# A change to a kernel

A Trainium2 kernel in raw Bass. Each change is traced through the code before it is run; then its result is given, and at the end why.

## The inputs

From the reference program:

~~~python
D_MODEL = 2048
BATCH = 1
SEQ = 256
DEPTH = 1
CHUNK = 64
EPS = 1e-6
NEG_INF = -1e30
D_MIX = D_MODEL
SSD_HEADS = 16
SSD_HEAD_DIM = (D_MIX // 2) // SSD_HEADS
D_SSD = SSD_HEADS * SSD_HEAD_DIM
SSD_GROUPS = 2
D_STATE = 128
CONV_WIDTH = 4
CONV_DIM = D_SSD + 2 * SSD_GROUPS * D_STATE
ATT_HEADS = 16
ATT_KV_HEADS = 2
ATT_HEAD_DIM = (D_MIX - D_SSD) // ATT_HEADS
D_ATT = ATT_HEADS * ATT_HEAD_DIM
D_KV = ATT_KV_HEADS * ATT_HEAD_DIM
WINDOW = 128
WINDOW_CHUNKS = WINDOW // CHUNK
IN_SPLITS = (D_SSD, D_SSD + CONV_DIM, D_SSD + CONV_DIM + SSD_HEADS,
             D_SSD + CONV_DIM + SSD_HEADS + D_ATT,
             D_SSD + CONV_DIM + SSD_HEADS + D_ATT + D_KV)
IN_PROJ_DIM = D_SSD + CONV_DIM + SSD_HEADS + D_ATT + 2 * D_KV
PEER_HEADS = 8
PEER_N_KEYS = 128
PEER_N_EXPERTS = PEER_N_KEYS * PEER_N_KEYS
PEER_QUERY_DIM = 256
PEER_HALF = PEER_QUERY_DIM // 2
PEER_TOPK = 16
PEER_TOKEN_BLOCK = 128
kernel_name = "hybrid_ssd_swa_sink_peer_block"
def setup_inputs(seed: int = 0) -> dict:
    key = jax.random.key(seed)
    ks = jax.random.split(key, 18)
    f32 = jnp.float32
    nl = DEPTH
    def nrm(k, shape, scale):
        return jax.random.normal(k, shape, f32) * scale
    def gain(k, shape):
        return 1.0 + 0.02 * jax.random.normal(k, shape, f32)
    dt0 = jnp.exp(jax.random.uniform(ks[5], (nl, SSD_HEADS), f32, math.log(1e-3), math.log(1e-1)))
    return {
        "x": nrm(ks[0], (BATCH, SEQ, D_MODEL), 1.0),
        "norm1_g": gain(ks[1], (nl, D_MODEL)),
        "w_in": nrm(ks[2], (nl, D_MODEL, IN_PROJ_DIM), D_MODEL ** -0.5),
        "conv_w": nrm(ks[3], (nl, CONV_WIDTH, CONV_DIM), CONV_WIDTH ** -0.5),
        "conv_b": nrm(ks[4], (nl, CONV_DIM), 0.02),
        "dt_bias": dt0 + jnp.log(-jnp.expm1(-dt0)),
        "a_log": jnp.log(jax.random.uniform(ks[6], (nl, SSD_HEADS), f32, 1.0, 16.0)),
        "d_skip": gain(ks[7], (nl, SSD_HEADS)),
        "ssd_norm_g": gain(ks[8], (nl, D_SSD)),
        "attn_sinks": nrm(ks[9], (nl, ATT_HEADS), 0.5),
        "attn_norm_g": gain(ks[10], (nl, D_ATT)),
        "w_out": nrm(ks[11], (nl, D_MIX, D_MODEL), D_MIX ** -0.5),
        "norm2_g": gain(ks[12], (nl, D_MODEL)),
        "peer_wq": nrm(ks[13], (nl, D_MODEL, PEER_HEADS * PEER_QUERY_DIM), D_MODEL ** -0.5),
        "peer_keys": nrm(ks[14], (nl, PEER_HEADS, 2, PEER_N_KEYS, PEER_HALF), PEER_HALF ** -0.5),
        "peer_u": nrm(ks[15], (nl, PEER_N_EXPERTS, D_MODEL), D_MODEL ** -0.5),
        "peer_v": nrm(ks[16], (nl, PEER_N_EXPERTS, D_MODEL), PEER_HEADS ** -0.5),
        "norm_f_g": gain(ks[17], (D_MODEL,)),
    }
def setup_inputs(seed=0):
    import zlib
    import numpy as np
    out = dict(_drawn_inputs(seed))
    spreads = {}
    factors = {'conv_b': 2.71,
     'd_skip': 18.557,
     'ssd_norm_g': 12.06,
     'attn_sinks': 8.0,
     'attn_norm_g': 11.344,
     'norm2_g': 10.62,
     'norm_f_g': 7.97}
    for name, (base, spread) in spreads.items():
        noise = np.random.default_rng([zlib.crc32(name.encode()), seed]).standard_normal(out[name].shape)
        drawn = base * np.exp(spread * noise) if base else spread * noise
        out[name] = __import__('jax').numpy.asarray(drawn.astype(out[name].dtype))
    for name, factor in factors.items():
        out[name] = (out[name] * factor).astype(out[name].dtype)
    return out
~~~

## The kernel

This version passes the check below. Parts that the changes do not touch are left out, as marked.

~~~python
from contextlib import ExitStack
import concourse.bass as bass
from concourse import mybir
F32 = mybir.dt.float32
F32R = mybir.dt.float32r
U32 = mybir.dt.uint32
ALU = mybir.AluOpType
ACT = mybir.ActivationFunctionType
AX = mybir.AxisListType.X
ds = bass.ds
P = 128
T = 256
D = 2048
KT = D // P
TB = T // P
SSD_HEADS, HEAD_DIM, GROUPS = 16, 64, 2
D_SSD = SSD_HEADS * HEAD_DIM
SSD_TILES = D_SSD // P
CONV_W = 4
CONV_TILES = SSD_TILES + 2 * GROUPS
PEER_HEADS, TOPK, N_KEYS = 8, 16, 128
EPS = 1e-6
LOWEST = -3.0e38
BLK = T + P
# ... lines 25 to 30 stand in the diff
C_V_TAB = C_U + N_KEYS
C_END = C_V_TAB + N_KEYS
# ... lines 33 to 37 left out
BATCH_CHUNKS = ROUTE_SPAN * BATCH_STEPS
BATCH = BATCH_STEPS * TOPK
ZERO_CHUNKS = 4
PIECE = 1024
H_PARTS = 4
RING = 4
X_T, H_T, Y_T, SQ, XN = (k * KT * T for k in range(5))
_small = {}
# ... lines 46 to 49 left out
    _small[_name] = (_at, _n)
    _at += _n
SMALL = _at
class Order:
    def __init__(self, eng, sem):
        self.eng, self.sem, self.n, self.here = eng, sem, 0, 0
    def step(self, ins):
        ins.then_inc(self.sem, 1)
        self.n = self.n + 1
        self.here += 1
    def settle(self):
        self.eng.wait_ge(self.sem, self.n)
    def enter(self, i, per):
        self.base, self.per, self.here = self.n, per, 0
        self.n = self.base + i * per
    def leave(self, rounds):
        assert self.here == self.per, (self.here, self.per)
# ... lines 67 to 72 stand in the diff
        def sb(stack, name, cols, dt=F32):
            return stack.enter_context(nc.sbuf_tensor(name, [P, cols], dt))
        def sem(name):
            return ctx.enter_context(nc.semaphore(name))
        raw = sb(ctx, "raw", RING * PIECE)
        high = sb(ctx, "high", RING * PIECE, F32R)
# ... lines 79 to 83 left out
        big = sb(ctx, "big", N_KEYS * T)
        side = sb(ctx, "side", 1536)
        consts = sb(ctx, "consts", 2 * P)
        ident, iota = consts[:, 0:P], consts[:, P:2 * P]
        with ExitStack() as early:
            act_hi = sb(early, "act_hi", KT * T, F32R)
            act_lo = sb(early, "act_lo", KT * T, F32R)
# ... lines 91 to 97 left out
        ps = ctx.enter_context(nc.psum_tensor("ps", [P, 8, 512], F32))
        def view(at, cols):
            return big[:, at:at + cols]
        x_sb, h_sb, y_sb, sq_sb, xn_sb = (view(a, KT * T) for a in (X_T, H_T, Y_T, SQ, XN))
        UP = CONV_W - 1 + T + 1
        CONV_IN, XBC = 20480, 20480 + CONV_TILES * UP
        QZ = XBC + CONV_TILES * T
        conv_in = view(CONV_IN, CONV_TILES * UP).rearrange("p (c u) -> p c u", u=UP)
        X_TOK = H_T
        x_tok = view(X_TOK, TB * D_SSD)
        E_AT = H_T + TB * D_SSD
        expo = [view(E_AT + k * BLK, BLK) for k in range(2)]
        m_sb = [view(E_AT + (2 + k) * BLK, BLK) for k in range(2)]
        xdt = [view(E_AT + 4 * BLK + k * P, P) for k in range(2)]
        TAIL = QZ + KT * T
        cb_m = [view(TAIL + g * BLK, BLK) for g in range(GROUPS)]
        k_t = view(TAIL + 2 * BLK, T)
        v_t = view(TAIL + 2 * BLK + T, T)
# ... lines 116 to 127 stand in the diff
        A3 = A2 + 4 * BLK
        prob_t = [view(A3 + k * 2 * BLK, 2 * BLK).rearrange("p (e m) -> p e m", e=2) for k in range(2)]
# ... lines 130 to 132 left out
        SCORES = QZ
# ... lines 134 to 151 left out
        rs_v, rs_r = (view(XBC + (2 + 3 * k) * T, 3 * T) for k in range(2))
        h_sq = [view(XBC + (8 + k) * T, T) for k in range(2)]
        h_sum = view(XBC + 10 * T, T)
        rstd1 = view(TAIL + 2 * BLK + 3 * T + 4 * SSD_HEADS, T)
        def sm(name, lo=0, n=None):
            at, size = _small[name]
            return side[:, at + lo:at + lo + (size if n is None else n)]
        zeros = side[:, SMALL:SMALL + T]
# ... lines 160 to 165 stand in the diff
        keys_in = sem("keys_in")
        raw_in = [sem(f"raw_in{k}") for k in range(RING)]
        hi_done = sem("hi_done")
        lo_done = sem("lo_done")
        used = sem("used")
        taken = sem("taken")
        squared = sem("squared")
# ... lines 173 to 178 stand in the diff
        tile_ok = sem("tile_ok")
        tile_hi = sem("tile_hi")
# ... lines 181 to 183 left out
        x_summed = sem("x_summed")
        dve_own = sem("dve_own")
        pads_ok = sem("pads_ok")
        conv_ok = sem("conv_ok")
        silu_ok = sem("silu_ok")
# ... lines 189 to 201 stand in the diff
        y_ok = sem("y_ok")
        y_out = sem("y_out")
# ... lines 204 to 230 left out
        last_sq = sem("last_sq")
        last_var = sem("last_var")
# ... lines 233 to 238 stand in the diff
        @block.sync
        def _(sp):
            def load(c, par, src):
                for half in range(2):
                    s = 2 * par + half
                    if not (isinstance(c, int) and c < 2):
                        sp.wait_ge(lo_done, 2 * c + half - 3)
                    sp.dma_start(slot(raw, s), src[:, half * PIECE:(half + 1) * PIECE]).then_inc(raw_in[s], 16)
            def load_all(tab, first, count, extra=None):
                with sp.Fori(0, count // 2) as i:
                    for j in range(2):
                        load(first + 2 * i + j, (first + j) % 2, tab[2 * i + j])
                        if extra:
# ... lines 252 to 268 stand in the diff
                dst = gate_scratch[ds(ZERO_CHUNKS * group, ZERO_CHUNKS)].rearrange("r c t -> c r t")
                src = zeros.rearrange("p (o t) -> p o t", o=1).broadcast_to([P, ZERO_CHUNKS, T])
                sp.dma_start(dst, src).then_inc(cleared, 16)
            sp.wait_ge(zeros_ok, 1)
            load_all(w_out, C_OUT, KT, lambda e, par: clear(e))
            load_all(w_q, C_WQ, 2 * PEER_HEADS, lambda e, par: clear(KT + e))
            sp.wait_ge(taken, C_WQ)
            sp.dma_start(h_scratch, h_sb).then_inc(h_saved, 16)
# ... lines 277 to 293 left out
            for q in range(H_PARTS + 2):
# ... lines 295 to 298 left out
                else:
                    a, b = (q - H_PARTS) * D // 2, (q - H_PARTS + 1) * D // 2
                    sp.dma_start(g_last[:, a:b], g_f[:, a:b]).then_inc(gf_in, 16)
            second_table(H_PARTS + 2, N_KEYS // 2 - 1)
            for tb in range(TB):
                for q in range(2):
                    sp.wait_ge(last_ok, 2 * tb + q + 1)
                    n = D // 2
                    sp.dma_start(out[tb * P:(tb + 1) * P, q * n:(q + 1) * n],
                                 big[:, (2 * tb + q) * n:(2 * tb + q + 1) * n]).then_inc(stored, 16)
# ... lines 309 to 330 stand in the diff
                pool.wait_ge(picks_ok, r // BATCH_STEPS + 1)
                if h:
                    pool.wait_ge(scattered[(h - 1) * TB + tb], 16 * TOPK)
                for at in range(r * TOPK, (r + 1) * TOPK):
                    nc.gpsimd.indirect_dma_start(
                        out=gate_cells, out_offset=bass.IndirectOffsetOnAxis(ap=cells_sb[:, at:at + 1], axis=0),
# ... lines 337 to 392 stand in the diff
                nc.scalar.activation(q_in[j], big[:, ds(QZ + s * T, T)], ACT.Copy,
                                     scale=float(HEAD_DIM) ** -0.5).then_inc(q_ok, 1)
            def take_pt(s, j):
                act.wait_ge(pt_ok, s + 1)
                nc.scalar.activation(prob_t[j], ps[:, 4:6, 0:BLK], ACT.Copy).then_inc(pt_out, 1)
# ... lines 398 to 442 left out
            act.wait_ge(o_out, SSD_TILES)
            square_y(2)
            square_y(3)
            act.wait_ge(mix_ok, 2)
# ... lines 447 to 453 stand in the diff
                cut_high(C_OUT + m + 1, (C_OUT + j + 1) % 2)
# ... lines 455 to 458 left out
                nc.scalar.activation(h_sq[j], h_sb[:, ds(m * T, T)], ACT.Square).then_inc(h_squared, 1)
# ... lines 460 to 525 left out
        def _(dve):
            own = Order(dve, dve_own)
            V = nc.vector
            def cut_low_piece(c, par, half):
                s = 2 * par + half
                dve.wait_ge(hi_done, 2 * c + half + 1)
                V.tensor_tensor(slot(low, s), slot(raw, s), slot(high, s).bitcast(F32),
                                ALU.subtract).then_inc(lo_done, 1)
            def cut_low(c, par):
                for half in range(2):
                    cut_low_piece(c, par, half)
            def newton(v, r):
                t = v
                own.step(V.reciprocal(r, r))
                own.settle()
                own.step(V.scalar_tensor_tensor(out=t, in0=r, scalar=-0.5, in1=v, op0=ALU.mult, op1=ALU.mult))
                own.settle()
                own.step(V.tensor_tensor(t, t, r, ALU.mult))
                own.settle()
                own.step(V.scalar_tensor_tensor(out=r, in0=t, scalar=1.5, in1=r, op0=ALU.add, op1=ALU.mult))
                own.settle()
            def inverse_root(k, v, r, sums):
                dve.wait_ge(summed, k + 1)
                for bank, n, at, width in sums:
                    ins = V.tensor_scalar(v[:, at:at + n], ps[:, bank, 0:n], 1.0 / width, EPS, ALU.mult, ALU.add)
# ... lines 551 to 560 stand in the diff
                    for kk in range(4 * q, 4 * q + 4):
                        ins = scale_tile(kk)
# ... lines 563 to 667 stand in the diff
                V.tensor_tensor(m_sb[p], expo[p], big[:, ds(TAIL + (s // steps) * BLK, BLK)], ALU.mult)
                for b in range(TB):
# ... lines 670 to 672 left out
                ins.then_inc(m_ok, 1)
# ... lines 674 to 680 left out
            def ssd_step(s, j, first=False):
                c = C_Q + s + 1
                for p in range(2):
                    seg(2 * s + p, p)
                cut_low_piece(c, (C_Q + j + 1) % 2, 0)
                weigh(2 * s, 0, s)
                weigh(2 * s + 1, 1, s)
                cut_low_piece(c, (C_Q + j + 1) % 2, 1)
# ... lines 689 to 695 stand in the diff
                for j in range(2):
                    ssd_step(2 * i + j, j)
# ... lines 698 to 746 left out
            half = SSD_TILES // GROUPS
            def scale_y(kk):
                a, b, n = kk * T, (kk + 1) * T, min(kk // half, 2)
# ... lines 750 to 756 stand in the diff
                V.tensor_tensor(lo[:, ds(m * T, T)], y_sb[:, ds(m * T, T)], hi[:, ds(m * T, T)].bitcast(F32),
                                ALU.subtract).then_inc(tile_lo, 1)
# ... lines 759 to 942 left out
            for tb in range(TB):
# ... lines 944 to 948 left out
                for q in range(2):
                    n = D // 2
                    V.scalar_tensor_tensor(
# ... lines 952 to 954 left out
                        op0=ALU.mult, op1=ALU.mult).then_inc(last_ok, 1)
        @block.tensor
# ... lines 957 to 965 stand in the diff
                    pe.wait_ge(lo_done, 2 * c + half + 1)
                    if ready:
# ... lines 968 to 973 stand in the diff
                        mm(acc, wh, a_hi, start=(kk == 0), stop=False)
                        mm(acc, wh, a_lo, start=False, stop=False)
                        ins = mm(acc, wl, a_hi, start=False, stop=(kk == KT - 1))
                    ins.then_inc(used, 1)
                    if midway and half == 0:
                        midway()
            def sum_tiles(bank, lo, tiles, src, start=True, stop=True):
                for n, t in enumerate(tiles):
# ... lines 982 to 1027 stand in the diff
                    pe.wait_ge(y_out, h - 1)
                dst = ps[p * HEAD_DIM:(p + 1) * HEAD_DIM, 4 + p, 0:T]
                mm(dst, xdt[p][:, 0:HEAD_DIM], m_sb[p][:, 0:T], start=True, stop=True)
                mm(dst[:, P:T], xdt[p][:, HEAD_DIM:P], m_sb[p][:, T:BLK], start=False, stop=True,
                   skip_group_check=True).then_inc(y_ok, 1)
            def ssd_step(s, j, first=False):
# ... lines 1034 to 1044 stand in the diff
            for p in range(2):
                y_of(SSD_HEADS - 2 + p, p)
            pe.wait_ge(y_out, SSD_HEADS)
            def logits(s, j):
                pe.wait_ge(q_ok, s + 1)
                for e in range(2):
                    rows = slice(e * HEAD_DIM, (e + 1) * HEAD_DIM)
                    q, kk = q_in[j][rows], k_t[rows]
# ... lines 1053 to 1091 left out
            half = SSD_TILES // GROUPS
            pe.wait_ge(squared, 5)
            sum_tiles(7, 0, range(half), sq_sb).then_inc(summed, 1)
            pe.wait_ge(squared, 6)
            sum_tiles(2, 0, range(2 * half, 3 * half), sq_sb, stop=False)
            pe.wait_ge(squared, 7)
# ... lines 1098 to 1104 stand in the diff
                    product(C_OUT + 2 * i + j, (C_OUT + j) % 2)
            query = dict(ins_hi=act2_hi, ins_lo=act2_lo)
            product(C_WQ, C_WQ % 2, ready=(tile_lo, KT // 2, KT), **query)
            pe.wait_ge(h_summed, 1)
            sum_tiles(7, 0, [0], h_sum).then_inc(summed, 1)
# ... lines 1110 to 1206 left out
    tri = np.concatenate([causal, np.ones((P, P), f32), causal], axis=1)
# ... lines 1208 to 1236 left out
        args.append(nc.dram_tensor(name, arrays[name].shape, F32, kind="ExternalInput").ap())
# ... lines 1238 to 1241 left out
~~~

## The check

Each version is built for the chip and then run in the instruction-level simulator with its race detector on. The run must end, and the outputs must be finite and agree with the reference within bounds. A version can fail by a data race, a semaphore race, a deadlock, NaN or inf, wrong values, a read of memory that it has not written, or a refusal by the build. The simulator fills memory that was never written with NaN and refuses most reads of bytes that still belong to an earlier tile. The race detector takes semaphore waits and drains, with what follows from them, as order. Queue order serves between TensorE's matmuls and transposes, except in the row-tile case below; on another engine it does not order a compute instruction's write after an earlier compute instruction's read, whatever the distance. It also counts as data races, when nothing orders them, two engines on one PSUM bank and 32-partition quadrant, reads included; two matmuls from different row tiles of one tiling mode into one bank and quadrant; and two Pool instructions in which different Q7 cores both read or both write the same 16 partitions, the cores being counted from each operand's start partition. A wait on an engine's compute instruction covers its earlier compute instructions. Most reads of SBUF or PSUM bytes last written under another tensor's name are refused, padding included.

## Change 1, to the kernel above

~~~diff
--- before.py
+++ after.py
@@ -25,6 +25,7 @@
 N_IN = 1 + CONV_TILES + 2 + 2 * SSD_TILES
 C_DT, C_CONV, C_K, C_V, C_Q = 0, 1, 1 + CONV_TILES, 2 + CONV_TILES, 3 + CONV_TILES
 C_Z = C_Q + SSD_TILES
+BC_TILES = 2 * GROUPS
 C_OUT = N_IN
 C_WQ = C_OUT + KT
 C_U = C_WQ + 2 * PEER_HEADS
@@ -67,6 +68,7 @@
         self.n = self.base + rounds * self.per
 def build(nc, x_t, small, id_iota, w_in, w_out, w_q, keys, u_tab, v_tab, g_f, out):
     h_scratch = nc.dram_tensor("h_scratch", (P, KT * T), F32).ap()
+    cs_scratch = nc.dram_tensor("cs_scratch", (1, SSD_HEADS * BLK), F32).ap()
     gate_scratch = nc.dram_tensor("gate_scratch", (N_KEYS, P, T), F32).ap()
     gate_cells = gate_scratch.rearrange("r c (t o) -> (r c t) o", o=1)
     with ExitStack() as ctx:
@@ -116,12 +118,15 @@
         v_tok = view(TAIL + 2 * BLK + 2 * T, TB * P)
         tok_t = view(TAIL + 2 * BLK + 3 * T, 4 * SSD_HEADS)
         assert TAIL + 2 * BLK + 4 * T + 4 * SSD_HEADS <= N_KEYS * T
-        cs_rows = view(SQ, SSD_HEADS * BLK)
+        cs_all = view(SQ, SSD_HEADS * BLK)
         DT = SQ + SSD_HEADS * BLK
-        dtv = [big[0:SSD_HEADS, DT + k * T:DT + (k + 1) * T] for k in range(6)]
-        cs = big[0:SSD_HEADS, DT + 6 * T:DT + 6 * T + BLK]
-        decay = big[0:SSD_HEADS, DT + 6 * T + BLK:DT + 6 * T + BLK + 1]
-        assert 6 * T + BLK + 1 <= 2048
+        dt_row = big[0:SSD_HEADS, DT:DT + T]
+        cs = big[0:SSD_HEADS, DT + T:DT + T + BLK]
+        decay = big[0:SSD_HEADS, DT + T + BLK:DT + T + BLK + 1]
+        DT_COLS = TB * SSD_HEADS
+        dtv = [view(DT + 2 * T + BLK + k * DT_COLS, DT_COLS) for k in range(5)]
+        dt_t = tok_t[:, 2 * SSD_HEADS:4 * SSD_HEADS]
+        assert 2 * T + BLK + 5 * DT_COLS <= 2048
         q_in = [view(SQ + k * T, T) for k in range(2)]
         A2 = SQ + 2 * T
         prob = [view(A2 + k * 2 * BLK, 2 * BLK).rearrange("p (e m) -> p e m", e=2) for k in range(2)]
@@ -160,6 +165,7 @@
         assert SMALL + T <= 6 * T
         gate_in = [side[:, (2 + k) * T:(3 + k) * T] for k in range(2)]
         w_full = [side[:, (4 + k) * T:(5 + k) * T] for k in range(2)]
+        gain_in = sem("gain_in")
         small_in = sem("small_in")
         consts_in = sem("consts_in")
         x_in = [sem(f"x_in{k}") for k in range(4)]
@@ -173,6 +179,8 @@
         summed = sem("summed")
         var_ok = sem("var_ok")
         root_ok = sem("root_ok")
+        x_hi = sem("x_hi")
+        x_lo = sem("x_lo")
         xn_ok = sem("xn_ok")
         xh_ok = sem("xh_ok")
         xl_ok = sem("xl_ok")
@@ -189,13 +197,20 @@
         dt_neg = sem("dt_neg")
         dt_exp = sem("dt_exp")
         cs_ok = sem("cs_ok")
-        rows_ok = sem("rows_ok")
+        dt_row_ok = sem("dt_row_ok")
+        dt_t_ok = sem("dt_t_ok")
+        dt_ok = sem("dt_ok")
+        cum_ok = sem("cum_ok")
+        cs_saved = sem("cs_saved")
+        cs_in = sem("cs_in")
+        cs_turned = sem("cs_turned")
+        tap_ok = sem("tap_ok")
         tr_ok = sem("tr_ok")
         tok_ok = sem("tok_ok")
         cb_ok = sem("cb_ok")
         cbm_ok = sem("cbm_ok")
-        small_t = sem("small_t")
-        bc_ok = sem("bc_ok")
+        v_turned = sem("v_turned")
+        v_tok_ok = sem("v_tok_ok")
         seg_ok = sem("seg_ok")
         exp_ok = sem("exp_ok")
         m_ok = sem("m_ok")
@@ -233,6 +248,14 @@
         last_root = sem("last_root")
         last_ok = sem("last_ok")
         stored = sem("stored")
+        def conv_tile(k):
+            return (k - 1 + SSD_TILES) % CONV_TILES
+        def convs(c):
+            if c < 4 or c > C_V:
+                return ()
+            if c < 10:
+                return (c - 3,)
+            return (7, 8) if c == 10 else (c - 2,)
         def slot(t, s):
             return t[:, s * PIECE:(s + 1) * PIECE]
         block = ctx.enter_context(nc.Block())
@@ -252,17 +275,27 @@
                             extra(2 * i + j, (first + j) % 2)
                 if count % 2:
                     load(first + count - 1, (first + count - 1) % 2, tab[count - 1])
-            sp.dma_start(side[:, 0:SMALL], small).then_inc(small_in, 16)
+            g_at, g_end = _small["g1"][0], _small["g1"][0] + KT
+            sp.dma_start(side[:, g_at:g_end], small[:, g_at:g_end]).then_inc(gain_in, 16)
             def load_x(k):
                 sp.dma_start(x_sb[:, k * 4 * T:(k + 1) * 4 * T], x_t[:, k * 4 * T:(k + 1) * 4 * T]).then_inc(x_in[k], 16)
+            def load_half(c, half, src):
+                s = 2 * c + half
+                sp.dma_start(slot(raw, s), src[:, half * PIECE:(half + 1) * PIECE]).then_inc(raw_in[s], 16)
             load_x(0)
+            load_half(0, 0, w_in[0])
             load_x(1)
-            load(0, 0, w_in[0])
+            load_half(0, 1, w_in[0])
             load_x(2)
             load_x(3)
-            load(1, 1, w_in[1])
+            bc_first = C_CONV + SSD_TILES
+            load(1, 1, w_in[bc_first])
+            sp.dma_start(side[:, 0:g_at], small[:, 0:g_at]).then_inc(small_in, 16)
+            sp.dma_start(side[:, g_end:SMALL], small[:, g_end:]).then_inc(small_in, 16)
             sp.dma_start(consts[:, :], id_iota).then_inc(consts_in, 16)
-            load_all(w_in[2:N_IN], 2, N_IN - 2)
+            load_all(w_in[bc_first + 1:C_K], 2, BC_TILES - 1)
+            load_all(w_in[C_CONV:bc_first], 1 + BC_TILES, SSD_TILES)
+            load_all(w_in[C_K:N_IN], C_K, N_IN - C_K)
             sp.wait_ge(conv_ok, CONV_TILES)
             sp.dma_start(key_t, keys).then_inc(keys_in, 16)
             def clear(group):
@@ -309,22 +342,11 @@
             sp.wait_ge(stored, 16 * 2 * TB)
         @block.gpsimd
         def _(pool):
-            pool.wait_ge(squared, 4)
-            n, done = KT * T // 2, 0
-            while n >= T:
-                ins = nc.gpsimd.tensor_tensor(out=sq_sb[:, 0:n], in0=sq_sb[:, 0:n], in1=sq_sb[:, n:2 * n], op=ALU.add)
-                ins.then_inc(x_summed, 1)
-                n //= 2
-                done += 1
-                pool.wait_ge(x_summed, done)
             pool.wait_ge(cs_ok, 1)
-            pool.wait_ge(consts_in, 16)
-            h16 = SSD_HEADS
-            nc.gpsimd.tensor_tensor(
-                out=cs_rows[0:h16, :].rearrange("p (h m) -> p h m", h=h16),
-                in0=cs.rearrange("p (o m) -> p o m", o=1).broadcast_to([h16, h16, BLK]),
-                in1=ident[0:h16, 0:h16].rearrange("p (h o) -> p h o", o=1).broadcast_to([h16, h16, BLK]),
-                op=ALU.mult).then_inc(rows_ok, 1)
+            rows = cs_scratch.rearrange("o (h m) -> (o h) m", h=SSD_HEADS)
+            nc.gpsimd.dma_start(rows, cs).then_inc(cs_saved, 16)
+            pool.wait_ge(cs_saved, 16)
+            nc.gpsimd.dma_start(cs_all, cs_scratch.broadcast_to([P, SSD_HEADS * BLK])).then_inc(cs_in, 16)
             pool.wait_ge(cleared, 16 * (N_KEYS // ZERO_CHUNKS))
             for r in range(ROUTE_STEPS):
                 h, tb = r // TB, r % TB
@@ -337,56 +359,85 @@
                         in_=gates_sb[:, at:at + 1], in_offset=None, compute_op=ALU.add).then_inc(scattered[r], 16)
         @block.scalar
         def _(act):
+            def cut_high_piece(c, par, half):
+                s = 2 * par + half
+                act.wait_ge(raw_in[s], 16 * ((c - par) // 2 + 1) if isinstance(c, int) else 8 * (c - par) + 16)
+                if not (isinstance(c, int) and c < 2):
+                    act.wait_ge(used, 2 * c + half - 3)
+                nc.scalar.activation(slot(high, s), slot(raw, s), ACT.Copy).then_inc(hi_done, 1)
             def cut_high(c, par):
                 for half in range(2):
-                    s = 2 * par + half
-                    act.wait_ge(raw_in[s], 16 * ((c - par) // 2 + 1) if isinstance(c, int) else 8 * (c - par) + 16)
-                    if not (isinstance(c, int) and c < 2):
-                        act.wait_ge(used, 2 * c + half - 3)
-                    nc.scalar.activation(slot(high, s), slot(raw, s), ACT.Copy).then_inc(hi_done, 1)
+                    cut_high_piece(c, par, half)
             def take(c, par, dst, func):
                 act.wait_ge(used, 2 * c + 2)
                 nc.scalar.activation(dst, ps[:, par, 0:T], func).then_inc(taken, 1)
             def root(k, v, r):
                 act.wait_ge(var_ok, k + 1)
                 nc.scalar.activation(r, v, ACT.Sqrt).then_inc(root_ok, 1)
-            def round_norm(k):
+            def round_norm():
                 for q in range(4):
-                    act.wait_ge(xn_ok, 4 * k + q + 1)
+                    act.wait_ge(xn_ok, q + 1)
                     a, b = q * 4 * T, (q + 1) * 4 * T
                     nc.scalar.activation(act_hi[:, a:b], xn_sb[:, a:b], ACT.Copy).then_inc(xh_ok, 1)
-            round_norm(0)
-            cut_high(0, 0)
+            act.wait_ge(gain_in, 16)
+            for q in range(4):
+                act.wait_ge(x_in[q], 16)
+                for kk in range(4 * q, 4 * q + 4):
+                    a, b = kk * T, (kk + 1) * T
+                    nc.scalar.activation(act_hi[:, a:b], x_sb[:, a:b], ACT.Copy,
+                                         scale=sm("g1", kk, 1)).then_inc(x_hi, 1)
+                if q < 2:
+                    cut_high_piece(0, 0, q)
+            cut_high(1, 1)
             for q in range(4):
                 a, b = q * 4 * T, (q + 1) * 4 * T
                 nc.scalar.activation(sq_sb[:, a:b], x_sb[:, a:b], ACT.Square).then_inc(squared, 1)
-            cut_high(1, 1)
+            cut_high(2, 0)
+            cut_high(3, 1)
             root(0, rs_v[:, 0:T], rstd1)
-            act.wait_ge(small_in, 16)
-            act.wait_ge(xl_ok, 4)
+            act.wait_ge(small_in, 32)
             nc.scalar.activation(decay, sm("a_log")[0:SSD_HEADS], ACT.Exp).then_inc(dt_exp, 1)
-            act.wait_ge(dt_neg, 1)
-            nc.scalar.activation(dtv[2], dtv[1], ACT.Exp).then_inc(dt_exp, 1)
-            with act.Fori(0, CONV_TILES // 2) as i:
-                for j in range(2):
-                    cut_high(C_CONV + 2 * i + j + 1, (C_CONV + j + 1) % 2)
-            cut_high(C_K + 1, (C_K + 1) % 2)
-            act.wait_ge(conv_ok, CONV_TILES)
-            bc = view(XBC + SSD_TILES * T, 2 * GROUPS * T)
-            nc.scalar.activation(bc, bc, ACT.Silu).then_inc(silu_ok, 1)
-            xs = view(XBC, SSD_TILES * T)
-            nc.scalar.activation(xs, xs, ACT.Silu).then_inc(silu_ok, 1)
-            cut_high(C_V + 1, (C_V + 1) % 2)
-            for b in range(4):
+            cut_high(4, 0)
+            def first_tap(k):
+                m = conv_tile(k)
+                act.wait_ge(taken, k + 1)
+                act.wait_ge(pads_ok, 1)
+                at = _small["conv_w"][0] + m * CONV_W
+                nc.scalar.activation(view(XBC + m * T, T), conv_in[:, m, 0:T], ACT.Identity,
+                                     scale=side[:, at:at + 1], bias=sm("conv_b", m, 1)).then_inc(tap_ok, 1)
+            def silu(k):
+                act.wait_ge(conv_ok, k)
+                t = view(XBC + conv_tile(k) * T, T)
+                nc.scalar.activation(t, t, ACT.Silu).then_inc(silu_ok, 1)
+            def take_tok(b):
                 act.wait_ge(tr_ok, b + 1)
-                nc.scalar.activation(x_tok[:, b * 512:(b + 1) * 512], ps[:, 4 + b, :], ACT.Copy).then_inc(tok_ok, 1)
+                dst = x_tok.rearrange("p (b n) -> p b n", b=TB)[:, :, 2 * b * P:2 * (b + 1) * P]
+                nc.scalar.activation(dst, ps[:, 4 + b, :].rearrange("p (b n) -> p b n", b=TB),
+                                     ACT.Copy).then_inc(tok_ok, 1)
+            for c in range(4, C_Q):
+                cut_high_piece(c + 1, (c + 1) % 2, 0)
+                for k in convs(c):
+                    first_tap(k)
+                cut_high_piece(c + 1, (c + 1) % 2, 1)
+                if c == 5:
+                    act.wait_ge(dt_neg, 1)
+                    nc.scalar.activation(dtv[2], dtv[1], ACT.Exp).then_inc(dt_exp, 1)
+                for k in convs(c - 1):
+                    silu(k)
+                if c > C_K - 1:
+                    take_tok(c - C_K)
             def ssd_step(s, j):
                 c, par = C_Q + s, (C_Q + j) % 2
                 for p in range(2):
                     act.wait_ge(seg_ok, 2 * s + p + 1)
                     nc.scalar.activation(expo[p], expo[p], ACT.Exp).then_inc(exp_ok, 1)
                 cut_high(c + 1, 1 - par)
-            with act.Fori(0, SSD_TILES // 2) as i:
+            silu(CONV_TILES)
+            ssd_step(0, 0)
+            take_tok(2)
+            ssd_step(1, 1)
+            take_tok(3)
+            with act.Fori(1, SSD_TILES // 2) as i:
                 for j in range(2):
                     ssd_step(2 * i + j, j)
             def scale_q(s, j):
@@ -447,7 +498,7 @@
             square_y(1)
             root(1, rs_v[:, 0:T], rs_r[:, 0:T])
             root(2, rs_v[:, T:], rs_r[:, T:])
-            round_norm(1)
+            round_norm()
             def round_tile(m, dst, src):
                 nc.scalar.activation(dst[:, ds(m * T, T)], src[:, ds(m * T, T)], ACT.Copy).then_inc(tile_hi, 1)
             def out_step(m, j):
@@ -551,10 +602,10 @@
                 ins.then_inc(var_ok, 1)
                 dve.wait_ge(root_ok, k + 1)
                 newton(v, r)
-            def scale_and_cut(k, scale_tile, after_first=None):
+            def scale_and_cut(scale_tile, after_first):
                 def low_part(q):
                     a, b = q * 4 * T, (q + 1) * 4 * T
-                    dve.wait_ge(xh_ok, 4 * k + q + 1)
+                    dve.wait_ge(xh_ok, q + 1)
                     V.tensor_tensor(act_lo[:, a:b], xn_sb[:, a:b], act_hi[:, a:b].bitcast(F32),
                                     ALU.subtract).then_inc(xl_ok, 1)
                 for q in range(4):
@@ -563,105 +614,145 @@
                     ins.then_inc(xn_ok, 1)
                     if q:
                         low_part(q - 1)
-                    elif after_first:
+                    else:
                         after_first()
                 low_part(3)
-            def take(c, par, dst, r, rows=P):
+            def take(c, bank, dst, r, rows=P):
                 dve.wait_ge(used, 2 * c + 2)
-                V.tensor_tensor(dst, ps[0:rows, par, 0:T], r[0:rows], ALU.mult).then_inc(taken, 1)
+                V.tensor_tensor(dst, ps[0:rows, bank, 0:T], r[0:rows], ALU.mult).then_inc(taken, 1)
             V.memset(zeros, 0.0).then_inc(zeros_ok, 1)
-            dve.wait_ge(small_in, 16)
-            def gain_x(kk):
-                if kk % 4 == 0:
-                    dve.wait_ge(x_in[kk // 4], 16)
-                a, b = kk * T, (kk + 1) * T
-                return V.tensor_scalar(xn_sb[:, a:b], x_sb[:, a:b], sm("g1", kk, 1), None, ALU.mult)
-            scale_and_cut(0, gain_x)
-            cut_low(0, 0)
+            for q in range(4):
+                for kk in range(4 * q, 4 * q + 4):
+                    a, b = kk * T, (kk + 1) * T
+                    dve.wait_ge(x_hi, kk + 1)
+                    V.scalar_tensor_tensor(out=act_lo[:, a:b], in0=x_sb[:, a:b], scalar=sm("g1", kk, 1),
+                                           in1=act_hi[:, a:b].bitcast(F32), op0=ALU.mult,
+                                           op1=ALU.subtract).then_inc(x_lo, 1)
+                if q < 2:
+                    cut_low_piece(0, 0, q)
             V.memset(conv_in[:, :, 0:CONV_W - 1], 0.0).then_inc(pads_ok, 1)
             cut_low(1, 1)
-            inverse_root(0, rs_v[:, 0:T], rstd1, [(7, T, 0, D)])
-            take(0, 0, dtv[0], rstd1, rows=SSD_HEADS)
+            quarter = lambda q: sq_sb[:, q * 4 * T:(q + 1) * 4 * T]
+            dve.wait_ge(squared, 2)
+            own.step(V.tensor_tensor(quarter(0), quarter(0), quarter(1), ALU.add))
+            dve.wait_ge(squared, 4)
+            own.step(V.tensor_tensor(quarter(2), quarter(2), quarter(3), ALU.add))
+            cut_low(2, 0)
+            own.settle()
+            V.tensor_tensor(quarter(0), quarter(0), quarter(2), ALU.add).then_inc(x_summed, 1)
+            cut_low(3, 1)
+            var = rs_v[:, 0:T]
+            dve.wait_ge(summed, 1)
+            V.tensor_scalar(var, ps[:, 7, 0:T], 1.0 / D, EPS, ALU.mult, ALU.add).then_inc(var_ok, 1)
+            dve.wait_ge(root_ok, 1)
+            newton(var, rstd1)
             h16 = SSD_HEADS
-            dve.wait_ge(taken, 1)
-            own.step(V.tensor_scalar(dtv[0], dtv[0], sm("dt_bias")[0:h16], None, ALU.add))
-            own.step(V.memset(dtv[5], 1.0))
+            def take_chunk(c):
+                if c == 0:
+                    take(0, 0, dt_row, rstd1, rows=h16)
+                    dve.wait_ge(small_in, 32)
+                    dve.wait_ge(taken, 1)
+                    V.tensor_scalar(dt_row, dt_row, sm("dt_bias")[0:h16], None, ALU.add).then_inc(dt_row_ok, 1)
+                elif c < C_K:
+                    m = conv_tile(c)
+                    take(c, c + 2 if c in (2, 3) else c % 2, conv_in[:, m, CONV_W - 1:CONV_W - 1 + T], rstd1)
+                else:
+                    take(c, c % 2, k_t if c == C_K else v_t, rstd1)
+            x, n, e, r, p = dtv
+            s1, s2, top = n, e, r
+            def dt_step(k):
+                own.settle()
+                if k == 0:
+                    dve.wait_ge(dt_t_ok, 1)
+                    own.step(V.tensor_copy(x, ps[:, 6, 0:DT_COLS]))
+                elif k == 1:
+                    V.scalar_tensor_tensor(out=n, in0=x, scalar=-1.0, in1=x, op0=ALU.mult,
+                                           op1=ALU.min).then_inc(dt_neg, 1)
+                elif k == 2:
+                    own.step(V.tensor_scalar(x, x, 0.0, None, ALU.max))
+                elif k == 3:
+                    dve.wait_ge(dt_exp, 2)
+                    own.step(V.tensor_scalar(r, e, 2.0, None, ALU.add))
+                elif k == 4:
+                    own.step(V.reciprocal(r, r))
+                elif k == 5:
+                    own.step(V.tensor_tensor(s1, e, r, ALU.mult))
+                elif k == 6:
+                    own.step(V.tensor_tensor(s2, s1, s1, ALU.mult))
+                elif k == 7:
+                    own.step(V.tensor_scalar(p, s2, 1.0 / 17, None, ALU.mult))
+                elif k < 15:
+                    own.step(V.scalar_tensor_tensor(out=p, in0=p, scalar=1.0 / (2 * (15 - k) + 1), in1=s2,
+                                                    op0=ALU.add, op1=ALU.mult))
+                elif k == 15:
+                    own.step(V.scalar_tensor_tensor(out=p, in0=p, scalar=1.0, in1=s1, op0=ALU.add, op1=ALU.mult))
+                elif k == 16:
+                    V.scalar_tensor_tensor(out=dt_t, in0=p, scalar=2.0, in1=x, op0=ALU.mult,
+                                           op1=ALU.add).then_inc(dt_ok, 1)
+            def tap(k, w):
+                m = conv_tile(k)
+                at = _small["conv_w"][0] + m * CONV_W + w
+                dst = view(XBC + m * T, T)
+                if w == 1:
+                    dve.wait_ge(tap_ok, k)
+                return V.scalar_tensor_tensor(out=dst, in0=conv_in[:, m, w:w + T], scalar=side[:, at:at + 1],
+                                              in1=dst, op0=ALU.mult, op1=ALU.add)
+            DT_AT = {5: 0, 6: 3, 7: 9, 8: 15}
+            for c in range(4):
+                if c < 3:
+                    take_chunk(c)
+                else:
+                    cut_low(4, 0)
+            for c in range(4, C_Q):
+                first = DT_AT[c] if c in DT_AT else 17
+                cut_low_piece(c + 1, (c + 1) % 2, 0)
+                if first < 17:
+                    dt_step(first)
+                cut_low_piece(c + 1, (c + 1) % 2, 1)
+                if first < 17:
+                    dt_step(first + 1)
+                take_chunk(c - 1)
+                if c in (5, 6, 7):
+                    dt_step(first + 2)
+                for k in convs(c):
+                    own.step(tap(k, 1))
+                    if c in (6, 7):
+                        dt_step(first + 3)
+                    own.settle()
+                    own.step(tap(k, 2))
+                    if c in (6, 7):
+                        dt_step(first + 4)
+                    own.settle()
+                    tap(k, 3).then_inc(conv_ok, 1)
+                    if c in (6, 7):
+                        dt_step(first + 5)
+                if c == 10:
+                    dve.wait_ge(cum_ok, 1)
+                    dve.wait_ge(dt_exp, 1)
+                    V.tensor_scalar(cs, ps[0:h16, 6, P:P + BLK], decay, -1.0, ALU.mult, ALU.mult).then_inc(cs_ok, 1)
+                if c == 11:
+                    for g in range(GROUPS):
+                        dve.wait_ge(cb_ok, g + 1)
+                        V.tensor_tensor(cb_m[g], ps[:, 2 + g, 0:BLK], sm("tri"), ALU.mult).then_inc(cbm_ok, 1)
+                if c == 13:
+                    dve.wait_ge(cs_turned, 1)
+                    own.step(V.tensor_copy(tok_t[:, 0:2 * h16], ps[:, 2, 0:2 * h16]))
+            dve.wait_ge(cbm_ok, GROUPS)
+            dve.wait_ge(dt_ok, 1)
+            dve.wait_ge(cs_in, 16)
             own.settle()
-            own.step(V.tensor_scalar(dtv[1], dtv[0], -1.0, None, ALU.mult))
-            own.settle()
-            V.tensor_tensor(dtv[1], dtv[1], dtv[0], ALU.min).then_inc(dt_neg, 1)
-            dve.wait_ge(dt_exp, 2)
-            own.step(V.tensor_scalar(dtv[3], dtv[2], 2.0, None, ALU.add))
-            own.settle()
-            own.step(V.reciprocal(dtv[3], dtv[3]))
-            own.settle()
-            own.step(V.tensor_tensor(dtv[1], dtv[2], dtv[3], ALU.mult))
-            own.settle()
-            own.step(V.tensor_tensor(dtv[2], dtv[1], dtv[1], ALU.mult))
-            own.settle()
-            own.step(V.tensor_scalar(dtv[3], dtv[2], 1.0 / 17, None, ALU.mult))
-            own.settle()
-            for k in range(7, 0, -1):
-                own.step(V.scalar_tensor_tensor(out=dtv[3], in0=dtv[3], scalar=1.0 / (2 * k + 1), in1=dtv[2],
-                                                op0=ALU.add, op1=ALU.mult))
-                own.settle()
-            own.step(V.scalar_tensor_tensor(out=dtv[3], in0=dtv[3], scalar=1.0, in1=dtv[1],
-                                            op0=ALU.add, op1=ALU.mult))
-            own.step(V.tensor_scalar(dtv[0], dtv[0], 0.0, None, ALU.max))
-            own.settle()
-            dt = dtv[4]
-            own.step(V.scalar_tensor_tensor(out=dt, in0=dtv[3], scalar=2.0, in1=dtv[0], op0=ALU.mult, op1=ALU.add))
-            own.settle()
-            own.step(V.tensor_scalar(dtv[3], dt, decay, -1.0, ALU.mult, ALU.mult))
-            own.settle()
-            own.step(V.tensor_tensor_scan(cs[:, 0:T], dtv[5], dtv[3], 0.0, ALU.mult, ALU.add))
-            V.tensor_tensor_scan(cs[:, T:BLK], dtv[5][:, 0:P], dtv[3][:, P:T], 0.0, ALU.mult,
-                                 ALU.add).then_inc(cs_ok, 1)
-            with dve.Fori(0, CONV_TILES // 2) as i:
-                own.enter(i, 3 * 2)
-                for j in range(2):
-                    m = 2 * i + j
-                    c, par = C_CONV + 2 * i + j, (C_CONV + j) % 2
-                    cut_low(c + 1, 1 - par)
-                    take(c, par, big[:, ds(CONV_IN + CONV_W - 1 + m * UP, T)], rstd1)
-                    dve.wait_ge(taken, c + 1)
-                    wc, bc = _small["conv_w"][0], _small["conv_b"][0]
-                    dst = big[:, ds(XBC + m * T, T)]
-                    for w in range(CONV_W):
-                        src = big[:, ds(CONV_IN + w + m * UP, T)]
-                        tap = side[:, ds(wc + w + m * CONV_W, 1)]
-                        if w == 0:
-                            ins = V.tensor_scalar(dst, src, tap, side[:, ds(bc + m, 1)], ALU.mult, ALU.add)
-                        else:
-                            ins = V.scalar_tensor_tensor(out=dst, in0=src, scalar=tap, in1=dst,
-                                                         op0=ALU.mult, op1=ALU.add)
-                        if w < CONV_W - 1:
-                            own.step(ins)
-                            own.settle()
-                    ins.then_inc(conv_ok, 1)
-            own.leave(CONV_TILES // 2)
-            cut_low(C_K + 1, (C_K + 1) % 2)
-            take(C_K, C_K % 2, k_t, rstd1)
-            cut_low(C_V + 1, (C_V + 1) % 2)
-            take(C_V, C_V % 2, v_t, rstd1)
-            for g in range(GROUPS):
-                dve.wait_ge(cb_ok, g + 1)
-                V.tensor_tensor(cb_m[g], ps[:, 2 + g, 0:BLK], sm("tri"), ALU.mult).then_inc(cbm_ok, 1)
-            dve.wait_ge(small_t, 1)
-            V.tensor_copy(tok_t, ps[:, 2, 0:4 * h16])
-            V.tensor_copy(v_tok, ps[:, 3, 0:TB * P]).then_inc(small_t, 1)
-            dve.wait_ge(small_t, 2)
-            dve.wait_ge(cbm_ok, GROUPS)
-            dve.wait_ge(tok_ok, 4)
             def seg(h, p):
-                dve.wait_ge(bc_ok, h + 1)
+                if not (isinstance(h, int) and h < 2):
+                    dve.wait_ge(m_ok, h - 1)
                 for b, (lo, hi) in enumerate(((0, T), (T, BLK))):
-                    ins = V.tensor_scalar(expo[p][:, lo:hi], ps[:, 2 + p, lo:hi],
+                    ins = V.tensor_scalar(expo[p][:, lo:hi], big[:, ds(SQ + lo + h * BLK, hi - lo)],
                                           big[:, ds(TAIL + 2 * BLK + 3 * T + b * h16 + h, 1)], 0.0,
                                           ALU.subtract, ALU.min)
                 ins.then_inc(seg_ok, 1)
             def weigh(h, p, s):
                 dve.wait_ge(exp_ok, h + 1)
+                if isinstance(h, int):
+                    dve.wait_ge(tok_ok, s // 2 + 1)
                 if not (isinstance(h, int) and h < 2):
                     dve.wait_ge(y_ok, h - 1)
                 steps = SSD_TILES // GROUPS
@@ -689,7 +780,13 @@
                 if not first:
                     for p in range(2):
                         y_take(2 * s - 2 + p, s - 1, p)
+                if first:
+                    take_chunk(C_V)
                 take(c - 1, (C_Q + j) % 2, big[:, ds(QZ + s * T, T)], rstd1)
+                if isinstance(s, int) and s == 1:
+                    dve.wait_ge(v_turned, 1)
+                    V.tensor_copy(v_tok, ps[:, 3, 0:TB * P]).then_inc(v_tok_ok, 1)
+                    dve.wait_ge(tok_ok, 4)
             for s in range(2):
                 ssd_step(s, s, s == 0)
             with dve.Fori(1, SSD_TILES // 2) as i:
@@ -750,7 +847,7 @@
                 return V.scalar_tensor_tensor(out=xn_sb[:, a:b], in0=y_sb[:, a:b], scalar=sm("g_mix", kk, 1),
                                               in1=rs_r[:, n * T:(n + 1) * T], op0=ALU.mult, op1=ALU.mult)
             inverse_root(1, rs_v[:, 0:T], rs_r[:, 0:T], [(7, T, 0, D_SSD // GROUPS)])
-            scale_and_cut(1, scale_y, lambda: inverse_root(
+            scale_and_cut(scale_y, lambda: inverse_root(
                 2, rs_v[:, T:], rs_r[:, T:], [(3, T, 0, D_SSD // GROUPS), (2, T, T, D - D_SSD)]))
             def tile_low(m, k, hi, lo):
                 dve.wait_ge(tile_hi, k + 1)
@@ -957,9 +1054,12 @@
         def _(pe):
             mm = nc.tensor.matmul
             def product(c, par, midway=None, ins_hi=None, ins_lo=None, ready=None):
-                if not (isinstance(c, int) and c < 2):
+                early = isinstance(c, int) and c < 6
+                if early and c > 3:
+                    pe.wait_ge(taken, c - 3)
+                elif not early:
                     pe.wait_ge(taken, c - 1)
-                acc = ps[:, par, 0:T]
+                acc = ps[:, c + 2 if early and c in (2, 3) else par, 0:T]
                 src_hi, src_lo = (act_hi, act_lo) if ins_hi is None else (ins_hi, ins_lo)
                 for half in range(2):
                     s = 2 * par + half
@@ -968,6 +1068,8 @@
                         pe.wait_ge(ready[0], ready[1 + half])
                     for k in range(8):
                         kk = 8 * half + k
+                        if early and c == 0:
+                            pe.wait_ge(x_lo, kk + 1)
                         a_hi, a_lo = src_hi[:, kk * T:(kk + 1) * T], src_lo[:, kk * T:(kk + 1) * T]
                         wh = high[:, s * PIECE + k * P:s * PIECE + (k + 1) * P]
                         wl = low[:, s * PIECE + k * P:s * PIECE + (k + 1) * P]
@@ -982,46 +1084,70 @@
                     ins = mm(ps[:, bank, lo:lo + T], sm("ones"), src[:, t * T:(t + 1) * T],
                              start=start and n == 0, stop=stop and n == len(tiles) - 1, skip_group_check=True)
                 return ins
-            product(0, 0, ready=(xl_ok, 2, 4))
-            pe.wait_ge(small_in, 16)
-            pe.wait_ge(x_summed, 4)
-            sum_tiles(7, 0, [0], sq_sb).then_inc(summed, 1)
-            for c in range(1, 3):
-                product(c, c % 2)
-            with pe.Fori(0, (C_Q - 3) // 2) as i:
-                for j in range(2):
-                    product(3 + 2 * i + j, (3 + j) % 2)
-            pe.wait_ge(silu_ok, 1)
+            def sum_x():
+                pe.wait_ge(small_in, 32)
+                pe.wait_ge(x_summed, 1)
+                sum_tiles(7, 0, range(4), sq_sb).then_inc(summed, 1)
             tile = lambda n: view(XBC + n * T, T)
-            for g in range(GROUPS):
-                b_t, c_t = tile(SSD_TILES + g), tile(SSD_TILES + GROUPS + g)
-                mm(ps[:, 2 + g, 0:T], b_t[:, 0:P], c_t, start=True, stop=True)
-                mm(ps[:, 2 + g, T:BLK], b_t[:, P:T], c_t[:, P:T], start=True, stop=True).then_inc(cb_ok, 1)
-            pe.wait_ge(silu_ok, 2)
-            pe.wait_ge(consts_in, 16)
-            for b in range(4):
-                for n in range(4):
-                    tb, ch = (4 * b + n) // SSD_TILES, (4 * b + n) % SSD_TILES
-                    ins = nc.tensor.transpose(ps[:, 4 + b, n * P:(n + 1) * P], tile(ch)[:, tb * P:(tb + 1) * P], ident)
+            h16 = SSD_HEADS
+            def turn_dt():
+                pe.wait_ge(dt_row_ok, 1)
+                pe.wait_ge(consts_in, 16)
+                for tb in range(TB):
+                    ins = nc.tensor.transpose(ps[:, 6, tb * h16:(tb + 1) * h16], dt_row[:, tb * P:(tb + 1) * P],
+                                              ident[0:h16, 0:h16])
+                ins.then_inc(dt_t_ok, 1)
+            def cumulate():
+                pe.wait_ge(dt_ok, 1)
+                cum, tri = ps[0:h16, 6, P:P + BLK], sm("tri")
+                mm(cum[:, 0:T], dt_t[:, 0:h16], tri[:, 0:T], start=True, stop=False, skip_group_check=True)
+                mm(cum[:, P:T], dt_t[:, h16:2 * h16], tri[:, 0:P], start=False, stop=True, skip_group_check=True)
+                mm(cum[:, T:BLK], dt_t[:, h16:2 * h16], tri[:, 0:P], start=False, stop=True,
+                   skip_group_check=True).then_inc(cum_ok, 1)
+            def c_by_b():
+                pe.wait_ge(silu_ok, BC_TILES)
+                for g in range(GROUPS):
+                    b_t, c_t = tile(SSD_TILES + g), tile(SSD_TILES + GROUPS + g)
+                    mm(ps[:, 2 + g, 0:T], b_t[:, 0:P], c_t, start=True, stop=True)
+                    mm(ps[:, 2 + g, T:BLK], b_t[:, P:T], c_t[:, P:T], start=True, stop=True).then_inc(cb_ok, 1)
+            def turn_cs():
+                pe.wait_ge(cs_ok, 1)
+                pe.wait_ge(cbm_ok, GROUPS)
+                for n, rows in enumerate((cs[:, 0:P], cs[:, T:BLK])):
+                    ins = nc.tensor.transpose(ps[:, 2, n * h16:(n + 1) * h16], rows, ident[0:h16, 0:h16])
+                ins.then_inc(cs_turned, 1)
+            def turn_x(b):
+                pe.wait_ge(silu_ok, BC_TILES + 2 * b + 2)
+                for tb in range(TB):
+                    for n in range(2):
+                        at = (2 * tb + n) * P
+                        ins = nc.tensor.transpose(ps[:, 4 + b, at:at + P], tile(2 * b + n)[:, tb * P:(tb + 1) * P], ident)
                 ins.then_inc(tr_ok, 1)
-            pe.wait_ge(cs_ok, 1)
-            pe.wait_ge(cbm_ok, GROUPS)
-            h16 = SSD_HEADS
-            for n, rows in enumerate((cs[:, 0:P], cs[:, T:BLK], dtv[4][:, 0:P], dtv[4][:, P:T])):
-                nc.tensor.transpose(ps[:, 2, n * h16:(n + 1) * h16], rows, ident[0:h16, 0:h16])
-            pe.wait_ge(taken, C_V + 1)
-            for tb in range(TB):
-                ins = nc.tensor.transpose(ps[:, 3, tb * P:(tb + 1) * P], v_t[:, tb * P:(tb + 1) * P], ident)
-            ins.then_inc(small_t, 1)
-            pe.wait_ge(rows_ok, 1)
-            pe.wait_ge(small_t, 2)
-            pe.wait_ge(tok_ok, 4)
-            def spread(h, p):
-                if not (isinstance(h, int) and h < 2):
-                    pe.wait_ge(seg_ok, h - 1)
-                mm(ps[:, 2 + p, 0:BLK], sm("ones")[0:h16, :], cs_rows_at(h), start=True, stop=True).then_inc(bc_ok, 1)
-            def cs_rows_at(h):
-                return big[0:h16, ds(SQ + h * BLK, BLK)]
+            def turn_v():
+                pe.wait_ge(taken, C_V + 1)
+                for tb in range(TB):
+                    ins = nc.tensor.transpose(ps[:, 3, tb * P:(tb + 1) * P], v_t[:, tb * P:(tb + 1) * P], ident)
+                ins.then_inc(v_turned, 1)
+            product(0, 0)
+            product(1, 1)
+            product(2, 0, sum_x)
+            product(3, 1)
+            product(4, 0)
+            turn_dt()
+            product(5, 1)
+            with pe.Fori(3, 5) as i:
+                for j in range(2):
+                    product(2 * i + j, j)
+            cumulate()
+            product(10, 0)
+            c_by_b()
+            product(11, 1)
+            product(12, 0)
+            turn_cs()
+            turn_x(0)
+            product(C_K, C_K % 2)
+            turn_x(1)
+            product(C_V, C_V % 2)
             def y_of(h, p):
                 pe.wait_ge(m_ok, h + 1)
                 if not (isinstance(h, int) and h < 2):
@@ -1034,11 +1160,12 @@
                 if not first:
                     for p in range(2):
                         y_of(2 * s - 2 + p, p)
-                for p in range(2):
-                    spread(2 * s + p, p)
                 product(C_Q + s, (C_Q + j) % 2)
-            for s in range(2):
-                ssd_step(s, s, s == 0)
+            ssd_step(0, 0, True)
+            turn_x(2)
+            turn_v()
+            ssd_step(1, 1)
+            turn_x(3)
             with pe.Fori(1, SSD_TILES // 2) as i:
                 for j in range(2):
                     ssd_step(2 * i + j, j)
@@ -1098,7 +1225,7 @@
             sum_tiles(2, 0, range(3 * half, KT), sq_sb, start=False)
             pe.wait_ge(squared, 8)
             sum_tiles(3, 0, range(half, 2 * half), sq_sb).then_inc(summed, 1)
-            product(C_OUT, C_OUT % 2, ready=(xl_ok, 6, 8))
+            product(C_OUT, C_OUT % 2, ready=(xl_ok, 2, 4))
             product(C_OUT + 1, (C_OUT + 1) % 2)
             with pe.Fori(1, KT // 2) as i:
                 for j in range(2):
~~~

### Trace

1. Hunks in order.
 - Constants: adds `BC_TILES` = 4 and DRAM `cs_scratch`.
 - Views: `cs_rows` becomes `cs_all`. The dt buffers change: `dt_row`, `cs`, `decay` stay on `0:SSD_HEADS`, while `dtv` of 5 x 32 columns, and `dt_t` inside `tok_t`, move to token layout.
 - Semaphores: `gain_in`, `x_hi`, `x_lo`, `dt_row_ok`, `dt_t_ok`, `dt_ok`, `cum_ok`, `cs_saved`, `cs_in`, `cs_turned`, `tap_ok`, `v_turned` and `v_tok_ok`. Helpers `conv_tile` and `convs`.
 - SP: the `small` load is split in three, the first loads are interleaved, and B/C tiles load before x tiles.
 - Pool: the adder tree and row product go; a DMA round trip through `cs_scratch` comes in.
 - ACT: scales x directly into `act_hi`, does the first tap and per-tile SiLU, and takes token tiles one by one.
 - DVE: low parts directly, square sums, dt steps interleaved with conv taps, and `seg` read from SBUF.
 - PE: banks 4 and 5 for chunks 2 and 3, dt transposes and cumulative matmuls in bank 6, spread removed. `xl_ok` thresholds become 2 and 4.

2. Space. `SQ` = 12288, `cs_all` ends at 18432 = `DT`. `dt_row` is 18432..18688, `cs` 18688..19072, `decay` 19072, `dtv` 19328..19488, under `CONV_IN` = 20480. No overlap. `cs_all` covers the squares, but its DMA follows `cs_ok`, which follows the DVE wait on `summed`, so the square readers are finished.

3. Loads. `bc_first` = 9, so chunk 1 is `w_in[9]`, chunks 2..4 are `w_in[10:13]`, chunks 5..12 are `w_in[1:9]`, and 13 onwards `w_in[13:31]`. `conv_tile(1)` = 8, `conv_tile(4)` = 11, `conv_tile(5)` = 0, `conv_tile(12)` = 7. These match. Chunk 5 in slot 2 waits 16*((5-1)//2+1) = 48, the third load there. The two `small_in` DMAs are waited for at 32 in every printed wait, the full count for both. Whether `g_at` can be 0 rests on lines left out.

4. Does DVE read `g1` or `x_sb` without a wait? It waits `x_hi >= kk+1`; ACT waited `gain_in` and `x_in[q]` before that increment. PE waits `x_lo >= kk+1` in chunk 0, which carries `act_hi` too. Closed.

5. Early pipeline, hunting a cycle. ACT `cut_high(2, 0)` needs `used` 1 and 2, given by product 0. `cut_high(3, 1)` needs 3 and 4, given by product 1, whose lows come from `cut_low(1, 1)`. DVE waits `summed`, from `sum_x` midway in product 2; that needs `lo_done` 5 and `x_summed`, both issued by DVE earlier. `root(0)` then answers `var_ok`. Product 4 needs `taken >= 1`, from `take_chunk(0)`. It progresses.

6. Banks. Chunks 0, 1, 2, 3 use banks 0, 1, 4, 5; chunk 4 reuses bank 0 after `taken` 1, chunk 5 bank 1 after `taken` 2, and chunk 6 waits `taken >= 5`. `take_chunk(3)` reads bank 5. Bank 6 columns 0:32 hold the turned dt, read before `dt_ok`; `cumulate` waits for `dt_ok`.

7. Cumulative values. The first matmul (`start=True`) writes bank columns 128:384; the second adds block 1 to 256:384; the third writes 384:512 with clear bits and therefore overwrites, as the Trainium skill's PSUM page describes for `has_written`. The three ranges reproduce the two former scans, assuming the printed `tri` layout. All are in bank 6, within 512 columns.

8. Conv loop, ACT against DVE. At c=4, `first_tap(1)` needs `taken` 2, already given. At c=10, `first_tap(8)` needs `taken` 9; DVE has taken chunks 0..8 after c=9, exactly 9. At c=14, `first_tap(12)` needs 13 and has 13. ACT does not wait for a take behind its own second cut. The taps `tap(k, 1)` and `tap(k, 2)` are each settled, and `tap_ok` orders tap 0.

9. The dt steps at c=5, `DT_AT[5]` = 0. The DVE order is: `cut_low_piece(6, 0, 0)`; `dt_step(0)`, an `own.step` copy into `x`; `cut_low_piece(6, 0, 1)`; `dt_step(1)`; `take_chunk(4)`; `dt_step(2)`. Step 1 is `V.scalar_tensor_tensor(out=n, in0=x, scalar=-1.0, in1=x, ...).then_inc(dt_neg, 1)`. It increments `dt_neg`, not `dve_own`. Step 2 is `own.step(V.tensor_scalar(x, x, 0.0, None, ALU.max))`, which writes `x` in place. Is that write ordered after the read by step 1?

10. Candidate waits. `own.settle()` in step 2 waits for `own.n`, whose last increment belongs to step 0; that covers step 0 and earlier only. `take_chunk(4)` waits `used >= 10`, from product 4 on PE, which precedes `turn_dt` and so precedes step 0's own data; it implies nothing about step 1. Its own instruction increments `taken`, unwaited on DVE here. The wait on `dt_exp` 2, which would imply `dt_neg` through ACT, first appears in step 3 at c=6. No line on DVE waits for step 1 before step 2. The removed code took its max of `dtv[0]` only after `dve.wait_ge(dt_exp, 2)`. Under the check, queue order outside PE does not put a write after an earlier read, so this stays open on every schedule.

11. Is any other overwrite like it? Step 5 writes `n` after ACT's read, ordered by `dt_exp` 2. Step 6 writes `e` after a settled step 5. Steps 7 to 15 each settle first. Step 16 writes `dt_t`, and the `tok_t[:, 0:32]` copy touches other columns. `seg` now waits `m_ok >= h-1` before rewriting `expo[p]`, which covers the previous reader. These close.

12. Later pieces, briefly. Pool writes `cs_scratch`, waits `cs_saved` 16, then reads it back; the Trainium skill's DMA page asks for exactly that wait. `turn_cs` writes bank 2 after `cbm_ok` 2. `turn_x(2)` writes bank 6 after `cs_ok`. `v_tok` copies bank 3 after `v_turned`.

13. Weighing. Nothing printed ahead of c=5 blocks or faults. The unordered overwrite of `x` by `dt_step(2)` behind the reads of `dt_step(1)` is met on the first pass, independently of timing. The forecast is a reported data race on `dtv[0]`, even though the numbers may come out right.

Verdict before the run: it fails with a data race (chance of passing: 7 in 100).

### Result

The version passed the check. It also gave the right result on a Trainium2 chip.

## Why change 1 passed

A near version deadlocked:

~~~text
DeadlockException: Deadlock detected!
simulate(): machine quiescent with 46 timeline(s) still parked — deadlock:
  core 0 I-1861: parked on SemWait { wait: SyncWait { sync_type: semaphore, id: 125, ant_name: Some("tile_ok"), wait_mode: sem_ge_imm, wait_value: Some(1), wait_reg: None }, receive_overhead_ns: 8 }
  core 0 I-3595: parked on SemWait { wait: SyncWait { sync_type: semaphore, id: 114, ant_name: Some("used"), wait_mode: sem_ge_imm, wait_value: Some(64), wait_reg: None }, receive_overhead_ns: 7 }
[cut]
~~~

From that version to this one:

~~~diff
--- before.py
+++ after.py
@@ -1226,5 +1226,5 @@
             pe.wait_ge(squared, 8)
             sum_tiles(3, 0, range(half, 2 * half), sq_sb).then_inc(summed, 1)
-            product(C_OUT, C_OUT % 2, ready=(xl_ok, 6, 8))
+            product(C_OUT, C_OUT % 2, ready=(xl_ok, 2, 4))
             product(C_OUT + 1, (C_OUT + 1) % 2)
             with pe.Fori(1, KT // 2) as i:
~~~

The easiest place to break is the `xl_ok` count. The old kernel ran `scale_and_cut` twice, so `xl_ok` reached 8, and the output product waited for 6 and 8. Now DVE forms the first `act_lo` itself and increments `x_lo`. Only the call with `scale_y` still increments `xl_ok`, through four `low_part` calls, so it ends at 4.

The near version kept `ready=(xl_ok, 6, 8)`. PE waits for 6 before the first half of chunk `C_OUT`, and nothing can supply it. `C_OUT` is 1 + 12 + 2 + 16 = 31, so its consumer waits for `used` at 2*31 + 2 = 64. The message prints exactly that wait, and a wait for `tile_ok` 1 that likely sits further downstream. The printed part does not show the `xl_ok` wait itself.

`ready=(xl_ok, 2, 4)` closes it. Two increments cover tiles 0 to 7, which the first half reads, and four cover all 16. The other ends were renumbered to match: `xn_ok` and `xh_ok` are both awaited at `q + 1`. The rule, from the code, is that a threshold may not exceed the increments that remain, and must still cover the tiles read.

The trace in hindsight. Steps 9 and 10 decided the forecast. They are right that no printed DVE wait names `dt_neg` between `dt_step(1)`, which reads `x`, and `own.step(V.tensor_scalar(x, x, 0.0, None, ALU.max))`. The false step was to call the race certain "on every schedule". The run reported none, which disagrees with the check's stated rule for a write after an earlier read; the printed material does not explain the difference. For the chip, the Trainium skill's VectorE page describes a pipe flush after each operation, but adds that a next operation which is not held starts earlier. These operands all start in the first quadrant, so that page alone does not prove the order. `take_chunk(4)` also stands between the two, and step 10 weighed it only for its wait and its own increment. The correct result on the chip shows no harm in that run, not a guarantee.

No step tested `xl_ok`. Step 1 noted the thresholds 2 and 4 and left them. Counting `.then_inc(xl_ok, 1)` over the one remaining `scale_and_cut` call gives 4, which shows before a run both that 6 and 8 would hang and that 2 and 4 suffice. The other counts in steps 2 to 8 recount correctly.

To carry over. When a change removes one of several producers of a cumulative semaphore, recount its increments and test every remaining threshold for being reachable and for covering the data read.
